# A change to a kernel

A Trainium2 kernel in Tile. Each change is traced through the code before it is run; then its result is given, and at the end why.

## The inputs

From the reference program:

~~~python
D_MODEL = 1024
BATCH = 1
SEQ = 1024
DEPTH = 2
A_HEADS = 4
A_DK = 64
A_DV = 128
B_HEADS = 4
B_DK = 128
B_DV = 128
B_CONV = 5
C_WIDTH = 512
C_CONV = 31
D_HEADS = 8
D_DH = 64
D_GROUPS = ((128, 1), (512, 4), (2048, 16))
REL_BUCKETS = 32
REL_MAX_DIST = 1024
CHUNK = 64
EPS = 1e-6
NEG = -1e30
MIX_EVEN = A_HEADS * A_DV + B_HEADS * B_DV
MIX_ODD = C_WIDTH + D_HEADS * D_DH
B_QKV = B_HEADS * (2 * B_DK + B_DV)
EVEN_SPLITS = (A_HEADS * A_DK, A_HEADS * A_DK, A_HEADS * A_DV, A_HEADS * A_DV, 4 * A_HEADS, B_QKV, 4 * B_HEADS, MIX_EVEN)
ODD_SPLITS = (C_WIDTH, C_WIDTH, D_HEADS * D_DH, D_HEADS * D_DH, D_HEADS * D_DH, MIX_ODD)
EVEN_IN = sum(EVEN_SPLITS)
ODD_IN = sum(ODD_SPLITS)
N_EVEN = (DEPTH + 1) // 2
N_ODD = DEPTH // 2
kernel_name = 'bidir_hybrid_mlstm_gdn_conformer_dilated'
_drawn_inputs = setup_inputs
def setup_inputs(seed: int = 0) -> dict:
    key = jax.random.key(seed)
    ks = jax.random.split(key, 24)
    f32 = jnp.float32
    def nrm(k, shape, sd):
        return jax.random.normal(k, shape, f32) * sd
    forget_b = jnp.linspace(3.0, 6.0, A_HEADS, dtype=f32)
    m_gate_b = jnp.concatenate([nrm(ks[6], (N_EVEN, 2, A_HEADS), 0.1), forget_b + nrm(ks[7], (N_EVEN, 2, A_HEADS), 0.1)], axis=1)
    dt = jnp.exp(jax.random.uniform(ks[8], (N_EVEN, 2, B_HEADS), f32, math.log(1e-3), math.log(1e-1)))
    dt_bias = dt + jnp.log(-jnp.expm1(-dt))
    a_log = jnp.log(jax.random.uniform(ks[9], (N_EVEN, 2, B_HEADS), f32, 1.0, 16.0))
    return {
        'x': nrm(ks[0], (BATCH, SEQ, D_MODEL), 1.0),
        'c': nrm(ks[1], (BATCH, D_MODEL), 1.0),
        'norm_g': 1.0 + nrm(ks[2], (DEPTH, D_MODEL), 0.02),
        'ada_w': nrm(ks[3], (DEPTH, D_MODEL, 3 * D_MODEL), D_MODEL ** -0.5),
        'ada_b': nrm(ks[4], (DEPTH, 3 * D_MODEL), 0.02),
        'ev_w_in': nrm(ks[5], (N_EVEN, D_MODEL, EVEN_IN), D_MODEL ** -0.5),
        'ev_m_gate_b': m_gate_b,
        'ev_dn_dt_bias': dt_bias,
        'ev_dn_a_log': a_log,
        'ev_dn_conv_w': nrm(ks[10], (N_EVEN, B_CONV, B_QKV), B_CONV ** -0.5),
        'ev_m_norm_g': 1.0 + nrm(ks[11], (N_EVEN, A_HEADS * A_DV), 0.02),
        'ev_dn_norm_g': 1.0 + nrm(ks[12], (N_EVEN, B_HEADS * B_DV), 0.02),
        'ev_w_out': nrm(ks[13], (N_EVEN, MIX_EVEN, D_MODEL), MIX_EVEN ** -0.5),
        'od_w_in': nrm(ks[14], (N_ODD, D_MODEL, ODD_IN), D_MODEL ** -0.5),
        'od_dw_w': nrm(ks[15], (N_ODD, C_CONV, C_WIDTH), C_CONV ** -0.5),
        'od_dw_b': nrm(ks[16], (N_ODD, C_WIDTH), 0.02),
        'od_ln_g': 1.0 + nrm(ks[17], (N_ODD, C_WIDTH), 0.02),
        'od_ln_b': nrm(ks[18], (N_ODD, C_WIDTH), 0.02),
        'od_w_out': nrm(ks[19], (N_ODD, MIX_ODD, D_MODEL), MIX_ODD ** -0.5),
        'rel_bias': nrm(ks[20], (REL_BUCKETS, D_HEADS), 0.5),
        'final_g': 1.0 + nrm(ks[21], (D_MODEL,), 0.02),
    }
def setup_inputs(seed=0):
    import zlib
    import numpy as np
    out = dict(_drawn_inputs(seed))
    spreads = {}
    factors = {'norm_g': 3.313,
     'ev_m_norm_g': 8.0,
     'ev_dn_norm_g': 8.0,
     'od_dw_b': 8.0,
     'od_ln_g': 8.0,
     'od_ln_b': 8.0,
     'final_g': 2.746}
    for name, (base, spread) in spreads.items():
        noise = np.random.default_rng([zlib.crc32(name.encode()), seed]).standard_normal(out[name].shape)
        drawn = base * np.exp(spread * noise) if base else spread * noise
        out[name] = jnp.asarray(drawn.astype(out[name].dtype))
    for name, factor in factors.items():
        out[name] = (out[name] * factor).astype(out[name].dtype)
    return out
~~~

## The kernel

This version passes the check below. Parts that the changes do not touch are left out, as marked.

~~~python
from contextlib import ExitStack
import numpy as np
import concourse.bass as bass
import concourse.tile as tile
from concourse import mybir
from concourse.masks import make_identity
from concourse._compat import with_exitstack
F32 = mybir.dt.float32
F32R = mybir.dt.float32r
AF = mybir.ActivationFunctionType
ALU = mybir.AluOpType
AX = mybir.AxisListType
PSUM = bass.MemoryType.PSUM
DRAM = bass.MemoryType.DRAM
P = 128
T = 1024
D = 1024
KT = 8
NCH = 8
# ... lines 20 to 43 left out
def trunk(ctx, tc, x, c, norm_g, ada_w, ada_b, ev_w_in, ev_m_gate_b, ev_dn_dt_bias, ev_dn_a_log,
# ... lines 45 to 47 left out
    def pool(name, bufs, space=None):
# ... lines 49 to 55 left out
    psb = pool("psb", 1, PSUM)
    U = pool("pu", 1).tile([P, 8448], F32, name="U")
    def part_of(t_, off, shape):
        n = 1
        for k in shape:
            n *= k
        ap = t_[:, off:off + n]
        if len(shape) == 2:
            return ap.rearrange("p (a b) -> p a b", b=shape[1])
        if len(shape) == 3:
            return ap.rearrange("p (a b c) -> p a b c", b=shape[1], c=shape[2])
        return ap
    def sl(off, *shape):
        return part_of(U, off, shape)
    def ring(off, n, *shape, of=None):
        size = 1
        for k in shape:
            size *= k
        i = 0
        while True:
            yield part_of(U if of is None else of, off + (i % n) * size, shape)
            i += 1
# ... lines 78 to 85 stand in the diff
        return ap.bitcast(F32)
    def low():
        return tc.high_priority(-100000)
    def behind(ins, first):
        tc.add_manual_dep(ins, first.name, mybir.DependencyInfo(mybir.DependencyClass.NoSync, mybir.DependencyReason.DATA),
# ... lines 91 to 94 left out
    def nm(s):
        uid[0] += 1
        return f"{s}_{uid[0]}"
    def htile(name):
        return wk.tile([P, 512], F32, tag="h", name=nm(name), bufs=3)
    def half(hf):
        return slice(hf * 512, hf * 512 + 512)
    def mm(o, l, r, s, e, shared=False):
        return nc.tensor.matmul(o, lhsT=l, rhs=r, start=s, stop=e, skip_group_check=shared).ins
# ... lines 104 to 107 left out
    diag4 = cst.tile([P, P], F32, name="diag4")
    nc.vector.memset(diag4, 0.0)
    for g in range(4):
        nc.vector.memset(diag4[32 * g:32 * g + 32, 32 * g:32 * g + 32], 1.0)
# ... lines 112 to 116 left out
    def tr(o, i):
        k = i.shape[0]
        nc.tensor.transpose(o, i, ident[:k, :k])
# ... lines 120 to 133 left out
    def load_ada(c0, tag):
        r = []
        for k2 in range(2):
            shape = [P, 4, 256]
            t_ = page(nm("ada"), shape, tag=tag) if tag else next(ada_r)
# ... lines 139 to 142 left out
    b_ = bank("vecps")
    tr(b_[:, 0:P], vst)
# ... lines 145 to 153 left out
    def ada_sum(tiles, name):
        acc = next(acc_r)
        for k in range(KT):
            w_ = tiles[k // 4][:, k % 4, :]
            if k == 0:
                nc.vector.tensor_scalar(out=acc, in0=w_, scalar1=cs[:, 0:1], scalar2=None, op0=ALU.mult)
# ... lines 160 to 167 stand in the diff
        nc.vector.tensor_tensor(out=modc[l][:, b0:b0 + n], in0=ps[:, 0:n], in1=vec[:, C_AB + 24 * l + b0:C_AB + 24 * l + b0 + n], op=ALU.add)
    def fold(l, k0, n):
        nc.vector.scalar_tensor_tensor(out=gs[l][:, k0:k0 + n], in0=modc[l][:, 8 + k0:8 + k0 + n], scalar=1.0,
                                       in1=vec[:, C_NG + 8 * l + k0:C_NG + 8 * l + k0 + n], op0=ALU.add, op1=ALU.mult)
    def token_rms(xt, junk):
        ss = wk.tile([P, 1], F32, tag="ss", name=nm("ss"), bufs=4)
        r = wk.tile([P, 1], F32, tag="rr", name=nm("rr"), bufs=4)
# ... lines 175 to 178 left out
    def to_hT(l, xns, ks, hT):
        hhi, hlo = hT
        for k in ks:
            ps = bank(nm("hps"), tag="B")
            for i, xn in enumerate(xns):
                tr(ps[:, i * P:(i + 1) * P], xn[:, k * P:(k + 1) * P])
            h = htile("h")
# ... lines 186 to 194 left out
    def wsplit(w_ap, name, own=False):
# ... lines 196 to 206 left out
        nc.scalar.copy(out=hi, in_=raw)
# ... lines 208 to 215 left out
    def project(w, hT, name, use):
        for hf in range(2):
            ps = ibank(nm(name))
# ... lines 219 to 223 left out
    ada = [[]]
    for i in range(2):
        load_x(2 * i)
        load_x(2 * i + 1)
        ada[0].append(load_ada(1024 * i, "h"))
    wgr = sl(6656, KT, 32)
# ... lines 230 to 241 left out
            nc.vector.tensor_scalar(out=xts[ti], in0=xts[ti], scalar1=r, scalar2=None, op0=ALU.mult)
    for ti in range(4):
# ... lines 244 to 250 stand in the diff
                          in_=wgr.rearrange("p k (g c) -> p k g c", g=4))
    nc.scalar.copy(out=wghi, in_=zg)
    nc.gpsimd.tensor_tensor(out=wglo, in0=zg, in1=f(wghi), op=ALU.subtract)
    group = [(wghi, wglo)]
    for h in range(2):
        group.append(wsplit(w0[:, 2064 + h * P:2064 + h * P + P], "dk", h == 1))
        if h == 0:
            ada.append([load_ada(c0 + 256, "h") for c0 in (0, 1024)])
    for ti in range(4, 8):
        load_x(ti)
    for g in range(2, 4):
        ada.append([load_ada(c0 + 256 * g, "k" if g == 3 and c0 else None) for c0 in (0, 1024)])
    cwst = sl(7040, P)
# ... lines 264 to 275 left out
    gps = [[], []]
    def first(g, hf):
# ... lines 278 to 284 stand in the diff
    columns(1)
    first(1, 0)
    for ti in range(4, 8):
        scale_x(ti)
    first(0, 1)
    first(1, 1)
    columns(2)
    first(2, 0)
    columns(3)
    first(2, 1)
    first(3, 0)
    first(3, 1)
    cw = cst.tile([P, 60], F32, name="cw")
    b_ = bank("cwps", tag="B")
    tr(b_[:, 0:P], cwst)
# ... lines 300 to 312 left out
    ssq = cst.tile([P, NCH, 4], F32, name="ssq")
    ivr = cst.tile([P, NCH, 4], F32, name="ivr")
    def conv_in():
        xp = page(nm("xp"), (P, T + 4))
# ... lines 317 to 319 left out
    def conv5(xp, cidx, y):
        w_ = lambda j: cw[:, j * 12 + cidx:j * 12 + cidx + 1]
        nc.vector.tensor_scalar(out=y, in0=xp[:, 0:T], scalar1=w_(0), scalar2=None, op0=ALU.mult)
        for j in range(1, 5):
            nc.vector.scalar_tensor_tensor(out=y, in0=xp[:, j:j + T], scalar=w_(j), in1=y, op0=ALU.mult, op1=ALU.add)
        nc.scalar.activation(out=xp[:, 0:T], in_=y, func=AF.Tanh, scale=0.5)
        nc.vector.scalar_tensor_tensor(out=y, in0=xp[:, 0:T], scalar=1.0, in1=y, op0=ALU.add, op1=ALU.mult)
    def conv5s(xp, cidx, y):
        for hf in range(2):
# ... lines 329 to 336 left out
    def squares(b_, ss, q, h):
        junk = wk.tile([P, P], F32, tag="junk", name=nm("junk"))
        for i in range(4):
            nc.scalar.activation(out=junk, in_=b_[:, i * P:(i + 1) * P], func=AF.Square,
                                 accum_out=ss[:, q * 4 + i, h:h + 1])
    def turn(src, q, tag="t"):
        b_ = bank(nm("turn"), tag=tag)
        for i in range(4):
            tr(b_[:, i * P:(i + 1) * P], src[:, (q * 4 + i) * P:(q * 4 + i + 1) * P])
        return b_
# ... lines 347 to 349 left out
    def dn_k(h, xp):
        conv5(xp, 4 + h, kT[h])
        for q in range(2):
            b_ = turn(kT[h], q)
            squares(b_, ssk, q, h)
            t_ = htile("kt")
            nc.scalar.copy(out=t_, in_=b_)
            put_t(kt_d, t_, q, h)
    mac_r = ring(7424, 2, 512)
    g_row = dr.tile([2, D], F32, name="g_row")
    def modulation():
        for l, c0 in ((0, 2048), (0, 2560), (1, 0), (1, 1024), (1, 512), (1, 1536), (1, 2048), (1, 2560)):
            acc = sl(6912, 512)
            for k in range(KT):
                t_ = next(mac_r)
                ld = nc.sync.dma_start(out=t_, in_=ada_w[l, k * P:(k + 1) * P, c0:c0 + 512])
                behind(ld.ins, pace["load"])
                nc.scalar.mul(out=t_ if k else acc, in_=t_, mul=cs[:, k:k + 1])
                if k:
                    nc.gpsimd.tensor_tensor(out=acc, in0=acc, in1=t_, op=ALU.add)
# ... lines 370 to 372 left out
                yield
            with tc.issue_after(pace["mm"]):
# ... lines 375 to 381 stand in the diff
                    nc.vector.tensor_tensor(out=b_, in0=ps[0:1], in1=b_, op=ALU.add)
                    nc.sync.dma_start(out=g_row[l:l + 1, c0 - 2048:c0 - 1536], in_=b_)
        pace["done"] = True
    pace["gen"] = modulation()
    row_r = ring(0, 6, T)
    def rtile(name):
        return next(row_r)
    Pg = rtile("Pg")
    for hf in range(2):
        nc.scalar.activation(out=Pg[:, half(hf)], in_=gps[hf][0], func=AF.Identity, scale=gv[:, 1:2], bias=gv[:, 5:6])
    xps = []
    for h in range(2):
        xp, use = conv_in()
        for hf in range(2):
            use(hf, gps[hf][1 + h])
        xps.append(xp)
    for h in range(2):
        dn_k(h, xps[h])
    for h in range(2, 4):
        xp, use = conv_in()
        in0(2064 + h * P, "dk", use)
        dn_k(h, xp)
# ... lines 404 to 412 left out
        for r_, pos in zip(rst, (0, P - 1)):
# ... lines 414 to 509 left out
    def brow(src, d, ch):
        return src[4 * d:4 * d + 4, ch * P:(ch + 1) * P].rearrange("(o h) l -> o h l", o=1).to_broadcast([P, 4, P])
# ... lines 512 to 514 left out
    def dn_scales():
        nc.vector.tensor_scalar(out=ssk, in0=ssk, scalar1=4.0 * EPS, scalar2=None, op0=ALU.add)
        fl = lambda t_: t_.rearrange("p a b -> p (a b)")
        powh(fl(ivr), fl(ssk), 32, pos=True)
        nc.vector.tensor_scalar(out=ivr, in0=ivr, scalar1=0.5, scalar2=None, op0=ALU.mult)
        rec = cst.tile([P, NCH, 4], F32, name="rec")
        nc.vector.reciprocal(out=rec, in_=ssk)
        for d in range(2):
            nc.vector.tensor_tensor(out=cc[:, :, 4 * d:4 * d + 4], in0=bcol[:, :, 4 * d:4 * d + 4], in1=rec, op=ALU.mult)
        nc.vector.tensor_scalar(out=ncc, in0=cc, scalar1=-1.0, scalar2=None, op0=ALU.mult)
        nc.vector.tensor_tensor(out=ckef, in0=cc, in1=kef, op=ALU.mult)
    def decays(B_, d, ch):
        sel_mask(B_, d)
        for h in range(4):
            nc.scalar.activation(out=B_[:, h, :], in_=B_[:, h, :], func=AF.Exp, bias=ngc[:, ch, 4 * d + h:4 * d + h + 1])
# ... lines 530 to 532 left out
    def etile(tag):
        return wk.tile([P, 4, P], F32, tag=tag, name=nm("E"), bufs=2)
# ... lines 535 to 541 stand in the diff
        nc.sync.dma_start(out=B_, in_=gc_d[:, tcs].rearrange("(o r) l -> o r l", o=1).to_broadcast([P, 8, P]))
        for d in range(2):
            decays(B_[:, 4 * d:4 * d + 4, :], d, ch)
            for h in range(4):
                u = 4 * d + h
# ... lines 547 to 553 stand in the diff
        nc.scalar.copy(out=Nt, in_=ps)
        nc.sync.dma_start(out=nt_d[ch].rearrange("h i j -> i h j"), in_=Nt)
    def dn_inverse(n):
        NL = sl(0, 4160)
        iv_r = ring(4160, 2, 512)
        def iv(shape):
            n = 1
            for k in shape:
                n *= k
            return part_of(next(iv_r)[:, 0:n], 0, shape)
        sq = NL[:, 0:4096].rearrange("p (a b) -> p a b", b=64)
        for d, src in enumerate((nd_d[0], nt_d)):
            for b in range(2):
                bs = slice(64 * b, 64 * b + 64)
# ... lines 568 to 570 left out
        for k in range(30, 0, -1):
            m = 31 - k
            t_ = iv([2, k, m])
            nc.vector.tensor_tensor(out=t_, in0=D2[:, :, 0:k, k:k + 1].to_broadcast([P, 2, k, m]),
                                    in1=D2[:, :, k:k + 1, k + 1:32].to_broadcast([P, 2, k, m]), op=ALU.mult)
            nc.vector.tensor_tensor(out=D2[:, :, 0:k, k + 1:32], in0=D2[:, :, 0:k, k + 1:32], in1=t_, op=ALU.add)
# ... lines 577 to 584 stand in the diff
        lanes4 = [(d, b, slice(64 * d + 32 * b, 64 * d + 32 * b + 32)) for d in range(2) for b in range(2)]
        Z, AT, B = [sl(1024 * i, 32, 32) for i in range(3)]
        for t_, src, j, i in ((Z, xl_d[0], 0, 1), (AT, xl_d[1], 0, 0), (B, xl_d[0], 1, 1)):
# ... lines 588 to 632 stand in the diff
            put_t(vt_d, t_, q, h)
    gcol = cst.tile([P, 8], F32, name="gcol")
# ... lines 635 to 657 left out
        for hf in range(2):
# ... lines 659 to 677 left out
    def mlstm_weights(ch):
        tcs = slice(ch * P, ch * P + P)
        qk = next(qk_r)
        nc.sync.dma_start(out=qk, in_=mqk_d[:, :, tcs].rearrange("a p t -> p a t"))
        Ss = [bank(nm("S"), (P, 2, P), "B") for e in range(2)]
        for q in range(2):
            for e in range(2):
                hp = slice(e * 64, e * 64 + 64)
                mm(Ss[e][:, q, :], qk[hp, 2 + q, :], qk[hp, q, :], True, True)
        for d in range(2):
            E = etile("Em")
            nc.sync.dma_start(out=E, in_=brow(nmu_d, d, ch))
            sel_mask(E, d)
            for h in range(4):
                nc.scalar.activation(out=E[:, h, :], in_=E[:, h, :], func=AF.Exp, bias=acol[:, ch, 4 * d + h:4 * d + h + 1])
            for e in range(2):
                nc.vector.tensor_tensor(out=E[:, e::2, :], in0=Ss[e], in1=E[:, e::2, :], op=ALU.mult)
            nc.sync.dma_start(out=es_d[d, ch], in_=E)
    mmarks = {}
    def mlstm_step(j):
# ... lines 698 to 704 stand in the diff
                nc.sync.dma_start(out=qt, in_=qt_d[d, :, :, tcs].rearrange("q p t -> p q t"))
            v_ = next(mv_r)
            nc.sync.dma_start(out=v_[:, :, 0:P], in_=mv_d[tcs])
            den = wk.tile([P, 2, 2], F32, tag="den", name=nm("den"))
            pss = [bank(nm("num"), (P, 2, P + 1), "B") for e in range(2)]
            for q in range(2):
                for e in range(2):
                    pace["cps"] = mm(pss[e][:, q, :], E[:, 2 * q + e, :], v_[:, 2 * q + e, :],
                                     q == 0 or j == 0, j == 0, q > 0 and j > 0)
            if j > 0:
                for q in (1, 0):
                    for e in range(2):
                        hp = slice(e * 64, e * 64 + 64)
                        pace["cps"] = mm(pss[e][:, q, :], qt[hp, q, :], mC[d][hp, q, :], False, q == 0, q > 0)
            for e in range(2):
                nc.vector.tensor_tensor(out=den[:, e, :], in0=pss[e][:, :, P], in1=flo[:, ch, 4 * d + e:4 * d + 4:2], op=ALU.max)
# ... lines 721 to 727 stand in the diff
            for h in range(4):
                o_ = om[:, h, :]
# ... lines 730 to 735 left out
            nc.sync.dma_start(out=oml_d[ch], in_=om)
            seen1.add(ch)
# ... lines 738 to 744 stand in the diff
                    mC[d] = sl(6144 + 258 * d, 2, P + 1)
                for q in range(2):
# ... lines 747 to 751 left out
    def m_q(j):
        mq = page(nm("mq"), tag="a")
        in0(j * P, "mq", lambda hf, ps: nc.scalar.copy(out=mq[:, half(hf)], in_=ps))
        nc.sync.dma_start(out=mqk_d[j], in_=mq)
        for d in range(2):
            wb = page(nm("wb"), tag="a")
            for e in range(2):
                r_ = 4 * d + 2 * j + e
                nc.sync.dma_start(out=wb[e * 64:e * 64 + 64], in_=wrow_d[r_:r_ + 1].to_broadcast([64, T]))
# ... lines 761 to 763 left out
    def m_k(j):
        mk = page(nm("mk"))
# ... lines 766 to 772 stand in the diff
                nc.vector.tensor_tensor(out=t_.rearrange("p (c h d) -> p c h d", h=2, d=64),
                                        in0=b_.rearrange("p (c h d) -> p c h d", h=2, d=64),
                                        in1=kwf[:, q * 4:q * 4 + 4, h0:h0 + 2].rearrange("p c (h o) -> p c h o", o=1).to_broadcast([P, 4, 2, 64]),
                                        op=ALU.mult)
                nc.sync.dma_start(out=kw_d[d, q * 512:q * 512 + 512, 2 * j:2 * j + 2, :].rearrange("(c p) h d -> p c h d", p=P),
                                  in_=t_.rearrange("p (c h d) -> p c h d", h=2, d=64))
    def m_v(h):
# ... lines 780 to 786 stand in the diff
    VISITS = [0, 7, 1, 6, 2, 5, 3, 4]
    def mlstm(j):
        for ch in VISITS[0:4] if j == 0 else VISITS[2 * j + 2:2 * j + 4]:
# ... lines 790 to 808 stand in the diff
    def dn_step(j):
        for d in range(2):
            ch = j if d == 0 else NCH - 1 - j
            tcs = slice(ch * P, ch * P + P)
            u8 = slice(4 * d, 4 * d + 4)
            fb, sb = slice(64 * d, 64 * d + 64), slice(64 - 64 * d, 128 - 64 * d)
            Y = next(Y_r)
            nc.gpsimd.memset(Y[sb, :, fb], 0.0)
            for b in range(2):
                bs = slice(b * 64, b * 64 + 64)
                nc.sync.dma_start(out=Y[bs, :, bs], in_=xl_d[d][d, b, ch].rearrange("h j i -> j h i"))
            aux = next(aux_r)
            nc.sync.dma_start(out=aux[fb, 0], in_=xl_d[1 - d][d, d, ch].rearrange("h j i -> j h i"))
            nc.sync.dma_start(out=aux[fb, 1], in_=nd_d[d, ch, :, fb, sb].rearrange("h j i -> j h i"))
            ps = bank(nm("T1"), (P, 4, 64), "t")
            for h in range(4):
                mm(ps[sb, h, :], aux[fb, 1, h, :], aux[fb, 0, h, :], True, True)
            nc.scalar.copy(out=aux[sb, 0], in_=ps[sb])
            ps = bank(nm("T2"), (P, 4, 64), "t")
            for h in range(4):
                mm(ps[fb, h, :], aux[sb, 0, h, :], Y[sb, h, sb], True, True)
            nc.scalar.copy(out=Y[fb, :, sb], in_=ps[fb])
# ... lines 831 to 837 stand in the diff
                for h in range(4):
# ... lines 839 to 845 stand in the diff
                B_ = Bs[d]
                nc.sync.dma_start(out=at_d[1 - d, ch], in_=Bs[1 - d])
            vv = next(vv_r)
            nc.sync.dma_start(out=vv, in_=vt_d[tcs])
            if j > 0:
                ps = bank(nm("kS"), (P, 4, P), "A")
                for h in range(4):
                    mm(ps[:, h, :], kT[h][:, tcs], Sst[d][:, h, :], True, True)
# ... lines 854 to 856 left out
            ps = bank(nm("Yr"), (P, 4, P), "A")
            for h in range(4):
                mm(ps[:, h, :], Y[:, h, :], vv[:, h, :], True, True)
            for h in range(4):
                nc.scalar.mul(out=vv[:, h, :], in_=ps[:, h, :], mul=cc[:, ch, 4 * d + h:4 * d + h + 1])
            bc4 = lambda t_: t_[:, ch, u8].rearrange("p (h o) -> p h o", o=1).to_broadcast([P, 4, P])
            if j < NCH - 1:
                ke = next(ke_r)
                nc.sync.dma_start(out=ke, in_=kt_d[tcs])
                v2 = next(v2_r)
# ... lines 867 to 873 stand in the diff
                    pe_ = posE[:, ch, 4 * d + h:4 * d + h + 1]
                    if ch in seen2:
                        nc.vector.scalar_tensor_tensor(out=o_[:, h, :], in0=pq[:, h, :], scalar=pe_, in1=o_[:, h, :],
                                                       op0=ALU.mult, op1=ALU.add)
                    else:
                        nc.scalar.mul(out=o_[:, h, :], in_=pq[:, h, :], mul=pe_)
            if j < NCH - 1:
                pS = bank(nm("dS"), (P, 4, P), "A")
# ... lines 882 to 895 stand in the diff
                nc.vector.tensor_tensor(out=o_, in0=ps, in1=o_, op=ALU.add)
            else:
                nc.scalar.copy(out=o_, in_=ps)
            seen2.add(ch)
        return last
    def load_wout(w, gate, tags="h" * 16):
        his, los = [], []
        for k in range(KT):
            raw = wk.tile([P, D], F32, tag="wraw", name=nm("woraw"))
            nc.sync.dma_start(out=raw, in_=w[k * P:(k + 1) * P, :])
            for i, g_ in enumerate(gate):
# ... lines 907 to 910 left out
            nc.scalar.copy(out=hi, in_=raw)
# ... lines 912 to 915 left out
    def mix_split(m, n):
        hi = wk.tile([P, KT, P], F32R, tag="whi", name=nm("mhi"))
        lo = wk.tile([P, KT, P], F32R, tag="wlo", name=nm("mlo"))
        nc.scalar.copy(out=hi[:, 0:n], in_=m)
        nc.vector.tensor_tensor(out=lo[:, 0:n], in0=m, in1=f(hi[:, 0:n]), op=ALU.subtract)
        return [(hi[:, k, :], lo[:, k, :]) for k in range(n)]
    def out_tile(parts, wo, use):
        his, los = wo
        for hf in range(2):
            ps = ibank(nm("y"))
            s_ = half(hf)
            for k, (hi, lo) in enumerate(parts):
                mm(ps, hi, his[k][:, s_], k == 0, False)
                mm(ps, hi, los[k][:, s_], False, False)
                mm(ps, lo, his[k][:, s_], False, k == KT - 1)
# ... lines 931 to 933 left out
    nc.vector.tensor_scalar(out=ssq, in0=ssq, scalar1=4.0 * EPS, scalar2=128.0, op0=ALU.add, op1=ALU.mult)
    nc.vector.reciprocal(out=rq2, in_=ssq)
    powh(rqs.rearrange("p a b -> p (a b)"), ssq.rearrange("p a b -> p (a b)"), 32)
# ... lines 937 to 943 stand in the diff
            nc.scalar.activation(out=junk, in_=src[h // 4][:, h % 4, :], func=AF.Square, scale=128.0 ** -0.5,
                                 accum_out=ss[:, 0, h:h + 1])
# ... lines 946 to 949 left out
        g_ = page(nm("g"), (P, 8, P))
# ... lines 951 to 960 stand in the diff
        return g_
# ... lines 962 to 965 left out
    xo_r = ring(0, 6, D)
    def out0(ti, pool_, after):
        if pool_ is None:
            xt = page(nm("x"))
        else:
            xt = next(xo_r)
# ... lines 972 to 977 left out
        for t in after:
# ... lines 979 to 981 left out
        r = token_rms(xt, m_.rearrange("p a b -> p (a b)") if pool_ is None else sl(6144, D))
# ... lines 983 to 987 left out
    def half1(hf):
        r = []
        for ti in range(4 * hf, 4 * hf + 4):
            if ti not in kept:
                xt = next(xo_r)
# ... lines 993 to 998 left out
    for step, n in ((dn_step, 0), (m_k, 0), (m_k, 1), (gate_chunk, 0), (dn_step, 1), (mlstm, 0), (gate_chunk, 1), (dn_step, 2),
                    (gate_chunk, 2), (mlstm, 1), (dn_step, 3), (gate_chunk, 3), (mlstm, 2), (gate_chunk, 4), (gate_chunk, 5),
# ... lines 1001 to 1017 stand in the diff
        out0(ti, U, after)
    hT1[0] = alloc_hT(1, ("a", "k"))
    half1(0)
    for ti, after in ((5, (7,)), (6, ()), (7, ())):
        out0(ti, U, after)
# ... lines 1023 to 1028 left out
    nc.sync.dma_start(out=sn[0:8], in_=seen.to_broadcast([8, N1 + N23]))
    rb = sl(7168, 8)[0:32]
    nc.sync.dma_start(out=rb, in_=rel_bias)
    for a0, n in ((0, N1), (N1, N23)):
        b_ = bank(nm("rbps"))
        mm(b_[0:8, 0:n], rb, oh[0:32, a0:a0 + n], True, True)
# ... lines 1035 to 1039 left out
    for g, (a0, n) in enumerate(((0, N1), (N1, N23))):
# ... lines 1041 to 1050 left out
    b_ = bank("cw1ps")
# ... lines 1052 to 1059 left out
    def glu(cidx):
        u_ = page(nm("gbt"))
        xp = page(nm("xp31"), tag="h")
        wb, wa = [wsplit(w1[:, c0 + cidx * P:c0 + cidx * P + P], "g") for c0 in (512, 0)]
        for hf in range(2):
# ... lines 1065 to 1076 left out
    def conv31s(cidx, xp):
        y = us[cidx]
        for t0 in (0, 512):
            for d, w_ in taps(cidx):
                lo, hi = max(t0, -d), min(t0 + 512, T - d)
                if d == 0:
                    nc.scalar.activation(out=y[:, lo:hi], in_=xp[:, lo:hi], func=AF.Identity, scale=w_,
                                         bias=vec[:, C_DWB + cidx:C_DWB + cidx + 1])
                else:
                    t_ = htile("cv")[:, 0:hi - lo]
                    nc.scalar.mul(out=t_, in_=xp[:, lo + d:hi + d], mul=w_)
                    nc.gpsimd.tensor_tensor(out=y[:, lo:hi], in0=y[:, lo:hi], in1=t_, op=ALU.add)
    def conv31(cidx, xp):
        y = us[cidx]
        for d, w_ in taps(cidx):
            lo, hi = max(0, -d), min(T, T - d)
            if d == 0:
                nc.vector.tensor_scalar(out=y, in0=xp, scalar1=w_, scalar2=vec[:, C_DWB + cidx:C_DWB + cidx + 1],
                                        op0=ALU.mult, op1=ALU.add)
            else:
                nc.vector.scalar_tensor_tensor(out=y[:, lo:hi], in0=xp[:, lo + d:hi + d], scalar=w_, in1=y[:, lo:hi],
                                               op0=ALU.mult, op1=ALU.add)
    def layer_norm():
        sms = []
        for hf in range(2):
            s_ = half(hf)
            sm = htile("sm")
# ... lines 1104 to 1106 left out
            sms.append(sm)
# ... lines 1108 to 1114 stand in the diff
        for hf in range(2):
            s_ = half(hf)
            sq = [htile("sq") for i in range(2)]
            for i in range(4):
                nc.scalar.activation(out=sq[min(i, 1)], in_=us[i][:, s_], func=AF.Square)
# ... lines 1120 to 1126 stand in the diff
            nc.scalar.activation(out=rs, in_=rs, func=AF.Exp, scale=-0.5)
            for i in range(4):
                u_ = us[i][:, s_]
                nc.vector.tensor_tensor(out=u_, in0=u_, in1=rs, op=ALU.mult)
                th = htile("th")
# ... lines 1132 to 1138 left out
    def qkv(p_):
# ... lines 1140 to 1143 left out
        own = [slice(64 * e, 64 * e + 64) for e in range(2)]
        def use_q(hf, ps):
            s_ = half(hf)
            for e in range(2):
                hp, op = own[e], own[1 - e]
# ... lines 1149 to 1163 left out
        b_ = ibank(nm("vps"), (P, 4, P))
        tr(b_[0:64, 0, :], vT_[:, 0:64])
        tr(b_[0:64, 1, :], vT_[:, 960:1024])
        nc.scalar.copy(out=v1[0:64, 0:9:8, :], in_=b_[0:64, 0:2, :])
        for j0, n in ((1, 4), (5, 3)):
            b_ = ibank(nm("vps"), (P, 4, P))
            for j in range(n):
                o_ = 64 + (j0 + j - 1) * P
                tr(b_[:, j, :], vT_[:, o_:o_ + P])
            nc.scalar.copy(out=v1[:, j0:j0 + n, :], in_=b_[:, 0:n, :])
        for q in range(2):
            b_ = ibank(nm("vps"), (P, 4, P))
            for j in range(4):
                i = q * 4 + j
                tr(b_[:, j, :], r4(vT_)[:, i // 2, (i % 2) * P:(i % 2) * P + P])
            nc.scalar.copy(out=v2[:, q * 4:q * 4 + 4, :], in_=b_)
        return Q, K, KL, v1, v2
    def attention(p_, t_in):
        Q, K, KL, v1, v2 = t_in
        bias = sl(4608, 2, 640)
        for e in range(2):
            for g, (b0, n) in enumerate(((0, 256), (256, 384))):
                nc.sync.dma_start(out=bias[:, e, b0:b0 + n],
                                  in_=z_d[g, 2 * p_ + e, 0:P * 512].rearrange("(q l) -> q l", l=512)[:, 127:127 + n])
# ... lines 1188 to 1194 stand in the diff
            pss = [bank(nm("sc"), tag="A") for e in range(2)]
            for e in range(2):
                mm(pss[e][:, c0:c1], Q[e][:, q1], K[e][:, k1], True, False)
                mm(pss[e][:, 256:512], r4(Q[e])[:, i // 2, q2], r4(K[e])[:, i // 2, :], False, False, True)
            for e in range(2):
                hp = slice(64 * e, 64 * e + 64)
                mm(pss[e][:, 256:512], r4(Q[e])[hp, i // 2, q2], r4(KL)[hp, i // 2, :], False, False, True)
                mm(pss[e][:, c0:c1], Q[e][hp, q1], KL[hp, k1], False, True)
            for e in range(2):
                hp = slice(64 * e, 64 * e + 64)
                ps = pss[e]
                pt = wk.tile([P, 512], F32, tag=("E", "Em")[e], name=nm("pt"), bufs=2)
                PT = next(PT_r)
                mn1, mn2 = o2[:, 0, 130 + e:131 + e], o2[:, 1, 130 + e:131 + e]
                x1_, x2_ = pt[:, c0:c1], pt[:, 256:512]
                g0_ = 256 + (1 - hb) * P
# ... lines 1211 to 1216 left out
                tb = bank(nm("pT"), (P, 4, P), "B")
# ... lines 1218 to 1332 left out
    def load_acc(ti, pool_=None):
# ... lines 1334 to 1339 left out
    def add_out(ti, ms, k0, bank_=ibank):
        his, los = wo
        for hf in range(2):
# ... lines 1343 to 1353 left out
    for ti in range(EARLY):
# ... lines 1355 to 1358 left out
    for hf in range(2):
        s_ = half(hf)
        nc.vector.tensor_tensor(out=m7[:, s_], in0=m7[:, s_], in1=oT[:, s_], op=ALU.mult)
        nc.scalar.copy(out=m7hi[:, s_], in_=m7[:, s_])
        nc.vector.tensor_tensor(out=m7lo[:, s_], in0=m7[:, s_], in1=f(m7hi[:, s_]), op=ALU.subtract)
    for ti in range(EARLY):
# ... lines 1365 to 1378 left out
        b_ = next(pf)
        for hf in range(2):
# ... lines 1381 to 1387 left out
        for hf in range(2):
            nc.sync.dma_start(out=out[0, rows1(ti), half(hf)], in_=b_[:, half(hf)])
    for late, early in zip(range(EARLY, 8), ((0,), (1, 2), (3,), ())):
        load_acc(late, pf)
        add_out(late, load_mix(late) + last(late), 0)
        for ti in early:
# ... lines 1394 to 1412 left out
    for i, (shape, dtype) in enumerate(_OUTS):
# ... lines 1414 to 1419 left out
~~~

## The check

Each version is built for the chip and then run in the instruction-level simulator with its race detector on. The run must end, and the outputs must be finite and agree with the reference within bounds. A version can fail by a data race, a semaphore race, a deadlock, NaN or inf, wrong values, a read of memory that it has not written, or a refusal by the build. The simulator fills memory that was never written with NaN and refuses most reads of bytes that still belong to an earlier tile. Tile gives a tile its slot at its first write; tiles of one tag take their slots in the order in which the code first writes them, while other ready work may be reordered; a deadlock over slots is found when the kernel is built. The race detector takes semaphore waits and drains, with what follows from them, as order. Queue order serves between TensorE's matmuls and transposes, except in the row-tile case below; on another engine it does not order a compute instruction's write after an earlier compute instruction's read, whatever the distance. It also counts as data races, when nothing orders them, two engines on one PSUM bank and 32-partition quadrant, reads included; two matmuls from different row tiles of one tiling mode into one bank and quadrant; and two Pool instructions in which different Q7 cores both read or both write the same 16 partitions, the cores being counted from each operand's start partition. A wait on an engine's compute instruction covers its earlier compute instructions. Most reads of SBUF or PSUM bytes last written under another tensor's name are refused, padding included.

## Change 1, to the kernel above

~~~diff
--- before.py
+++ after.py
@@ -78,8 +78,9 @@
     PAGES = {"h": 16, "a": 8, "k": 4, "b": 3}
     def page(name, shape=(P, T), dt=F32, tag="b"):
         return pg.tile(list(shape), dt, tag=tag, name=name, bufs=PAGES[tag])
+    BANKS = {"t": 1, "A": 2, "B": 2, "C": 1}
     def bank(name, shape=(P, 512), tag="t"):
-        return psb.tile(list(shape), F32, tag=tag, name=name, bufs=2)
+        return psb.tile(list(shape), F32, tag=tag, name=name, bufs=BANKS[tag])
     def ibank(name, shape=(P, 512)):
         return psi.tile(list(shape), F32, tag="in", name=name)
     def f(ap):
@@ -160,8 +161,8 @@
             else:
                 nc.vector.scalar_tensor_tensor(out=acc, in0=w_, scalar=cs[:, k:k + 1], in1=acc, op0=ALU.mult, op1=ALU.add)
         return acc
-    def ada_cols(l, acc, b0):
-        ps = bank(nm("adaps"), tag="B")
+    def ada_cols(l, acc, b0, tag="t"):
+        ps = bank(nm("adaps"), tag=tag)
         n = acc.shape[1] // P
         for b in range(n):
             mm(ps[:, b:b + 1], acc[:, b * P:(b + 1) * P], one, True, True)
@@ -244,7 +245,7 @@
         scale_x(ti)
     def columns(g):
         for tiles, b0 in zip(ada[g], (2 * g, 8 + 2 * g)):
-            ada_cols(0, ada_sum(tiles, "ada"), b0)
+            ada_cols(0, ada_sum(tiles, "ada"), b0, "B")
         fold(0, 2 * g, 2)
     columns(0)
     nc.vector.tensor_copy(out=zg.rearrange("p k (g c) -> p k g c", g=4)[:, :, :, 0:8],
@@ -278,7 +279,7 @@
         ks = range(2 * g, 2 * g + 2)
         to_hT(0, xts[hf * 4:hf * 4 + 4], ks, hT[hf])
         if g == 0:
-            gps[hf] = [ibank(nm("first")) if hf == 0 and i < 2 else bank(nm("first"), tag="tAA"[i] if hf else "t") for i in range(len(group))]
+            gps[hf] = [ibank(nm("first")) if hf == 0 and i < 2 else bank(nm("first"), tag="CAA"[i] if hf else "t") for i in range(len(group))]
         for w_, ps in zip(group, gps[hf]):
             prod(ps, w_, hT[hf], ks)
     first(0, 0)
@@ -375,7 +376,7 @@
                 if c0 < 2048:
                     ada_cols(l, acc, c0 // P)
                 else:
-                    ps = bank(nm("gps"), tag="B")
+                    ps = bank(nm("gps"))
                     mm(ps[0:1], one, acc, True, True)
                     b_ = htile("grow")[0:1]
                     nc.sync.dma_start(out=b_, in_=ada_b[l:l + 1, c0:c0 + 512])
@@ -535,7 +536,7 @@
     n_r, nt_r = ring(0, 4, 8, P), ring(4096, 2, 4, P)
     def dn_system(ch):
         tcs = slice(ch * P, ch * P + P)
-        KK = bank(nm("KK"), (P, 4, P), "B")
+        KK = bank(nm("KK"), (P, 4, P), "A")
         for h in range(4):
             mm(KK[:, h, :], kT[h][:, tcs], kT[h][:, tcs], True, True)
         B_ = next(n_r)
@@ -547,7 +548,7 @@
                 nc.vector.scalar_tensor_tensor(out=B_[:, u, :], in0=KK[:, h, :], scalar=ncc[:, ch, u:u + 1],
                                                in1=B_[:, u, :], op0=ALU.mult, op1=ALU.mult)
             nc.sync.dma_start(out=nd_d[d, ch].rearrange("h j i -> j h i"), in_=B_[:, 4 * d:4 * d + 4, :])
-        ps = bank(nm("NT"), (P, 4, P), "A")
+        ps = bank(nm("NT"), (P, 4, P), "C")
         for h in range(4):
             tr(ps[:, h, :], B_[:, 4 + h, :])
         Nt = next(nt_r)
@@ -577,8 +578,9 @@
         nc.vector.memset(NL[:, 0:4096:65], 1.0)
         lane = lambda t_: t_.rearrange("d b c h j i -> (d b c h) (j i)")
         nc.sync.dma_start(out=lane(xl_d[0]), in_=NL[:, 0:4096])
+        tr_r = ring(4160, 3, 8, 64)
         for q in range(8):
-            r_ = iv([8, 64])
+            r_ = next(tr_r)
             nc.scalar.copy(out=r_, in_=sq[:, :, q * 8:q * 8 + 8].rearrange("p a b -> p b a"))
             nc.sync.dma_start(out=lane(xl_d[1])[:, q * 512:(q + 1) * 512], in_=r_.rearrange("p a b -> p (a b)"))
         part = lambda t_, d, b, j, i: t_[d, b].rearrange("c h j i -> j (c h) i")[32 * j:32 * j + 32, :, 32 * i:32 * i + 32]
@@ -588,45 +590,49 @@
             for d, b, g_ in lanes4:
                 nc.sync.dma_start(out=t_[g_], in_=part(src, d, b, j, i))
         VT = sl(3072, 4, 8, 32)
-        zd_r = ring(4096, 4, 4, 4, 32)
-        own = diag4.rearrange("p (o g i) -> p o g i", o=1, g=4).to_broadcast([P, 4, 4, 32])
-        spread = lambda ap: ap.rearrange("p u (o i) -> p u o i", o=1).to_broadcast([P, 4, 4, 32])
-        for ch in range(NCH):
-            u4 = slice(4 * ch, 4 * ch + 4)
-            ZD, GD = next(zd_r), next(zd_r)
-            nc.vector.tensor_tensor(out=ZD, in0=spread(Z[:, u4, :]), in1=own, op=ALU.mult)
-            ps = bank(nm("iG"), (P, 4, 32), "B")
-            for h in range(4):
-                mm(ps[:, h, :], ZD[:, h].rearrange("p g i -> p (g i)"), AT[:, 4 * ch + h, :], True, True)
+        ZD, GD = sl(4096, 8, 4, 32), sl(5120, 8, 4, 32)
+        own = diag4.rearrange("p (o g i) -> p o g i", o=1, g=4).to_broadcast([P, 8, 4, 32])
+        spread = lambda ap: ap.rearrange("p u (o i) -> p u o i", o=1).to_broadcast([P, 8, 4, 32])
+        def first_product(r):
+            nc.vector.tensor_tensor(out=ZD, in0=spread(Z[:, 8 * r:8 * r + 8, :]), in1=own, op=ALU.mult)
+            ps = bank(nm("iG"), (P, 8, 32), "A")
+            for u in range(8):
+                mm(ps[:, u, :], ZD[:, u].rearrange("p g i -> p (g i)"), AT[:, 8 * r + u, :], True, True)
+            return ps
+        ps = first_product(0)
+        for r in range(4):
             nc.vector.tensor_tensor(out=GD, in0=spread(ps), in1=own, op=ALU.mult)
-            ps = bank(nm("iV"), (P, 4, 32), "A")
-            for h in range(4):
-                mm(ps[:, h, :], GD[:, h].rearrange("p g i -> p (g i)"), B[:, 4 * ch + h, :], True, True)
-            nc.scalar.copy(out=Z[:, u4, :], in_=ps)
-            ps = bank(nm("iT"), (P, 4, 32), "t")
-            tr(ps.rearrange("p g j -> p (g j)"), Z[:, u4, :].rearrange("p h i -> p (h i)"))
-            nc.scalar.copy(out=VT[:, :, ch, :], in_=ps)
+            if r < 3:
+                ps = first_product(r + 1)
+            pv = bank(nm("iV"), (P, 8, 32), "C")
+            for u in range(8):
+                mm(pv[:, u, :], GD[:, u].rearrange("p g i -> p (g i)"), B[:, 8 * r + u, :], True, True)
+            nc.scalar.copy(out=Z[:, 8 * r:8 * r + 8, :], in_=pv)
+            pt_ = bank(nm("iT"), (P, 2, 4, 32), "C")
+            for c_ in range(2):
+                tr(pt_[:, c_].rearrange("p g j -> p (g j)"), Z[:, 8 * r + 4 * c_:8 * r + 4 * c_ + 4, :].rearrange("p h i -> p (h i)"))
+            nc.scalar.copy(out=VT[:, :, 2 * r:2 * r + 2, :], in_=pt_.rearrange("p c g j -> p g c j"))
         for d, b, g_ in lanes4:
             nc.sync.dma_start(out=part(xl_d[0], d, b, 0, 1), in_=Z[g_])
         for h in range(4):
             nc.sync.dma_start(out=xl_d[1][:, :, :, h, 32:64, 0:32].rearrange("d b c i j -> i (d b c) j"),
                               in_=VT[32 * h:32 * h + 32].rearrange("p g c j -> p (g c) j"))
     qT_d = dr.tile([4, P, T], F32, name="qT_d")
-    def dn_q(h, tags="tB"):
+    def dn_q(h):
         xp, use = conv_in()
         in0(1552 + h * P, "dq", use)
         y = page(nm("qT"))
-        (conv5s if h in (3,) else conv5)(xp, h, y)
+        conv5(xp, h, y)
         nc.sync.dma_start(out=qT_d[h], in_=y)
         for q in range(2):
-            squares(turn(y, q, tags[q]), ssq, q, h)
+            squares(turn(y, q), ssq, q, h)
     def dn_v(h):
         xp, use = conv_in()
         in0(2576 + h * P, "dv", use)
         y = page(nm("vT"))
-        (conv5s if h in (2,) else conv5)(xp, 8 + h, y)
+        conv5(xp, 8 + h, y)
         for q in range(2):
-            b_ = turn(y, q, "tt"[q])
+            b_ = turn(y, q)
             t_ = htile("vt")
             nc.vector.tensor_tensor(out=t_.rearrange("p (c d) -> p c d", d=P), in0=b_.rearrange("p (c d) -> p c d", d=P),
                                     in1=ivr[:, q * 4:q * 4 + 4, h:h + 1].to_broadcast([P, 4, P]), op=ALU.mult)
@@ -698,7 +704,7 @@
         for d in range(2):
             ch = j if d == 0 else NCH - 1 - j
             tcs = slice(ch * P, ch * P + P)
-            E = etile("E")
+            E = etile("Em")
             nc.sync.dma_start(out=E, in_=es_d[d, ch])
             if j > 0:
                 qt = next(qt_r)
@@ -721,7 +727,7 @@
                 nc.vector.scalar_tensor_tensor(out=den[:, e, :], in0=pss[e][:, :, P], scalar=-1.0, in1=den[:, e, :],
                                                op0=ALU.mult, op1=ALU.max)
             nc.vector.reciprocal(out=den, in_=den)
-            om = etile("Em")
+            om = next(om_r)
             if ch in seen1:
                 nc.sync.dma_start(out=om, in_=oml_d[ch])
             mmarks[j] = pace["cps"]
@@ -738,7 +744,7 @@
             if j < NCH - 1:
                 kw = next(kw_r)
                 nc.sync.dma_start(out=kw, in_=kw_d[d, tcs])
-                ps = bank(nm("Cps"), (P, 2, P + 1), "t")
+                ps = bank(nm("Cps"), (P, 2, P + 1), "B")
                 for h in range(4):
                     mm(ps[(h % 2) * 64:(h % 2) * 64 + 64, h // 2, :], kw[:, h, :], v_[:, h, :], True, True)
                 if j == 0:
@@ -766,7 +772,7 @@
         in0(256 + j * P, "mk", lambda hf, ps: nc.scalar.mul(out=mk[:, half(hf)], in_=ps, mul=0.125))
         nc.sync.dma_start(out=mqk_d[2 + j], in_=mk)
         for q in range(2):
-            b_ = turn(mk, q, "tB"[q])
+            b_ = turn(mk, q)
             for d in range(2):
                 t_ = htile("kw")
                 h0 = 4 * d + 2 * j
@@ -780,7 +786,7 @@
         vT = page(nm("vT"), tag="a")
         in0(512 + h * P, "mv", lambda hf, ps: nc.scalar.copy(out=vT[:, half(hf)], in_=ps))
         for q in range(2):
-            b_ = turn(vT, q, "tB"[q])
+            b_ = turn(vT, q)
             t_ = htile("mv")
             nc.scalar.copy(out=t_, in_=b_)
             put_t(mv_d, t_, q, h)
@@ -790,19 +796,20 @@
             mlstm_weights(ch)
         mlstm_step(j)
     def dn_lanes(n):
-        dn_scales()
         for ch in range(NCH):
             dn_system(ch)
         dn_inverse(0)
-    for step, n in ((m_v, 0), (m_v, 1), (dn_lanes, 0), (dn_q, 0), (dn_v, 0), (m_v, 2), (dn_q, 1), (m_q, 0), (dn_v, 1), (m_v, 3),
-                    (dn_q, 2), (m_q, 1), (dn_v, 2), (dn_q, 3), (dn_v, 3)):
+    dn_scales()
+    for step, n in ((m_v, 0), (m_v, 1), (dn_q, 0), (dn_v, 0), (dn_lanes, 0), (m_v, 2), (m_v, 3), (m_q, 0), (m_q, 1),
+                    (dn_q, 1), (dn_v, 1), (dn_q, 2), (dn_v, 2), (dn_q, 3), (dn_v, 3)):
         step(n)
     qt_pg, mv_pg, qk_pg, dq_pg = [page(n_, (P, 1032), tag="a") for n_ in ("qtkw", "mvc", "qkc", "dqc")]
     qt_r, kw_r, qk_r = ring(0, 2, 2, P, of=qt_pg), ring(512, 2, 4, 64, of=qt_pg), ring(0, 2, 4, P, of=qk_pg)
     mv_r, dq_r = ring(0, 2, 4, P + 1, of=mv_pg), ring(0, 2, 4, P, of=dq_pg)
     nc.gpsimd.memset(part_of(mv_pg, 0, (8, P + 1))[:, :, P:P + 1], 1.0)
     Sst = [None, None]
-    Y_r, aux_r, vv_r, ke_r, v2_r = [ring(1024 * i, 2, *sh) for i, sh in enumerate(((4, P), (2, 4, 64), (4, P), (4, P), (4, P)))]
+    Y_r, ke_r, v2_r, vv_r = [ring(1024 * i, 2, 4, P) for i in range(4)]
+    aux_r, om_r = ring(5120, 1, 2, 4, 64), ring(5632, 1, 4, P)
     ogd = [page(f"ogd{q}", (P, 2, 4, P), tag="a") for q in range(4)]
     at_d = dr.tile([2, NCH, P, 4, P], F32, name="at_d")
     seen2 = set()
@@ -831,7 +838,7 @@
             qc = next(dq_r)
             nc.sync.dma_start(out=qc, in_=qT_d[:, :, tcs].rearrange("h p t -> p h t"))
             if ch in seen2:
-                B_ = etile(("E", "Em")[d])
+                B_ = etile("E")
                 nc.sync.dma_start(out=B_, in_=at_d[d, ch])
             else:
                 ps = bank(nm("KQ"), (P, 4, P), "t")
@@ -839,7 +846,7 @@
                     mm(ps[:, h, :], kT[h][:, tcs], qc[:, h, :], True, True)
                 Bs = {}
                 for d_ in (d, 1 - d):
-                    B_ = Bs[d_] = etile(("E", "Em")[d_])
+                    B_ = Bs[d_] = etile("E")
                     nc.sync.dma_start(out=B_, in_=brow(gc_d, d_, ch))
                     decays(B_, d_, ch)
                     nc.vector.tensor_tensor(out=B_, in0=B_, in1=ps, op=ALU.mult)
@@ -867,7 +874,7 @@
                 nc.vector.tensor_tensor(out=v2, in0=ps, in1=bc4(ckef), op=ALU.mult)
             o_ = ogd[ch // 2][:, ch % 2]
             if j > 0:
-                pq = bank(nm("qS"), (P, 4, P), "t")
+                pq = bank(nm("qS"), (P, 4, P), "C")
                 for h in range(4):
                     mm(pq[:, h, :], qc[:, h, :], Sst[d][:, h, :], True, True)
                 for h in range(4):
@@ -882,14 +889,14 @@
                 for h in range(4):
                     mm(pS[:, h, :], ke[:, h, :], v2[:, h, :], True, True)
                 if j == 0:
-                    Sst[d] = sl(5120 + 512 * d, 4, P)
+                    Sst[d] = sl(4096 + 512 * d, 4, P)
                     nc.vector.tensor_copy(out=Sst[d], in_=pS)
                 else:
                     for h in range(4):
                         nc.vector.scalar_tensor_tensor(out=Sst[d][:, h, :], in0=Sst[d][:, h, :],
                                                        scalar=eglb[:, 4 * d + h, ch:ch + 1], in1=pS[:, h, :],
                                                        op0=ALU.mult, op1=ALU.add)
-            ps = bank(nm("o"), (P, 4, P), "t")
+            ps = bank(nm("o"), (P, 4, P), "C")
             for h in range(4):
                 last = mm(ps[:, h, :], B_[:, h, :], vv[:, h, :], True, True)
             if j > 0:
@@ -937,7 +944,7 @@
     def mix0(ti, early=False):
         ss = wk.tile([P, 2, 8], F32, tag="hss", name=nm("hss"))
         junk = wk.tile([P, P], F32, tag="junk", name=nm("junk"))
-        om = htile("om").rearrange("p (h d) -> p h d", h=4) if early else etile("E")
+        om = htile("om").rearrange("p (h d) -> p h d", h=4)
         nc.sync.dma_start(out=om, in_=oml_d[ti])
         src = [om, ogd[ti // 2][:, ti % 2]]
         for h in range(8):
@@ -951,10 +958,10 @@
         nc.sync.dma_start(out=g_, in_=mix_d[:, :, ti * P:(ti + 1) * P].rearrange("c p t -> p c t"))
         for i in range(2):
             i4 = slice(4 * i, 4 * i + 4)
-            n_ = etile("Em")
+            n_ = htile("n").rearrange("p (h d) -> p h d", h=4)
             nc.gpsimd.tensor_tensor(out=n_, in0=src[i],
                                     in1=ss[:, 1, i4].rearrange("p (h o) -> p h o", o=1).to_broadcast([P, 4, P]), op=ALU.mult)
-            b_ = bank(nm("nT"), (P, 4, P), "A")
+            b_ = bank(nm("nT"), (P, 4, P), "t")
             for h in range(4):
                 tr(b_[:, h, :], n_[:, h, :])
             nc.vector.tensor_tensor(out=g_[:, i4, :], in0=b_, in1=g_[:, i4, :], op=ALU.mult)
@@ -1001,17 +1008,19 @@
                     (dn_step, 4), (mlstm, 3)):
         step(n)
     half_done = gate_pair(6)
-    for step, n in ((mlstm, 4), (dn_step, 5), (mlstm, 5), (dn_step, 6), (mlstm, 6), (dn_step, 7), (mlstm, 7)):
-        step(n)
     assert next(pace["gen"], None) is None and pace.get("done")
+    mlstm(4)
     with tc.issue_after(half_done):
         g0 = [sl(7424 + 512 * i, 512) for i in range(2)]
         for i in range(2):
             nc.sync.dma_start(out=g0[i], in_=g_row[0:1, half(i)].to_broadcast([P, 512]))
         mixed.append(mix0(3, True))
         wo = load_wout(ev_w_out[0], g0)
-        for ti, after in ((3, (4,)), (4, (2,)), (2, (1,))):
+    for j, ti, after in ((5, 3, (4,)), (6, 4, (2,)), (7, 2, (1,))):
+        dn_step(j)
+        with tc.issue_after(half_done):
             out0(ti, None, after)
+        mlstm(j)
     fold(1, 0, 8)
     hT1 = [None, None]
     for ti, after in ((1, (0, 5)), (0, (6,))):
@@ -1108,7 +1117,7 @@
         yield
         for hf in range(2):
             s_ = half(hf)
-            b_ = bank(nm("mean"), tag="t")
+            b_ = bank(nm("mean"), tag="C")
             mm(b_, ones, sms[hf], True, True)
             for i in range(4):
                 nc.vector.tensor_tensor(out=us[i][:, s_], in0=us[i][:, s_], in1=b_, op=ALU.subtract)
@@ -1120,7 +1129,7 @@
                 if i:
                     nc.gpsimd.tensor_tensor(out=sq[0], in0=sq[0], in1=sq[1], op=ALU.add)
             yield
-            v_ = bank(nm("var"), tag="t")
+            v_ = bank(nm("var"), tag="C")
             mm(v_, ones, sq[0], True, True)
             rs = htile("rstd")
             nc.scalar.activation(out=rs, in_=v_, func=AF.Ln, bias=epsc)
@@ -1188,7 +1197,7 @@
         for i in range(8):
             c0, c1 = (64, 256) if i == 0 else (0, 192) if i == 7 else (0, 256)
             hb = i % 2
-            ob = bank(nm("ob"), (P, 2, 2, 64), "t")
+            ob = bank(nm("ob"), (P, 2, 2, 64), "tC"[hb])
             o2 = wk.tile([P, 2, 132], F32, tag="o2", name=nm("o2"))
             q1, k1 = slice(i * P, i * P + P), slice(i * P - 64 + c0, i * P - 64 + c1)
             q2 = slice(hb * P, hb * P + P)
~~~

### Trace

1. Hunks in order.
 - `BANKS`: per-tag bufs t 1, A 2, B 2, C 1 instead of 2 each for t, A, B.
 - `ada_cols` takes a tag, default t; `columns` passes "B".
 - `gps` for hf 1: "CAA" for "tAA". Modulation `gps` bank: B to t.
 - `KK` B to A; `NT` A to C.
 - `dn_inverse`: `tr_r` at U 4160, three of 512; four rounds of eight u, one ZD, one GD, banks A, C, C.
 - `dn_q`, `dn_v`, `m_k`, `m_v`: `turn` on t; `conv5` everywhere.
 - `mlstm_step`: E tag Em, `om` from `om_r`, `Cps` on B.
 - `dn_scales()` runs before the steps; `dn_lanes` after `dn_v` 0; U rings re-laid.
 - `dn_step`: `B_` on E for both directions; `qS`, `o` on C; `Sst` at 4096.
 - `mix0`: `om`, `n_` from `htile`, `nT` on t.
 - The assert and output work move ahead of `dn_step(5)`; `out0` is interleaved.
 - `mean`, `var` on C; `ob` on "tC"[hb].

2. PSUM space. The tags come to 1+2+2+1 = 6 banks. Before, three tags of two gave 6 as well, so the total with `psi` does not move. New shapes: (P,8,32) is 256 fp32 = 1 KiB and (P,2,4,32) is 1 KiB, each inside a 2 KiB bank, the limit that the Trainium skill's PSUM page gives one matmul. Every printed tag is a key of `BANKS`.

3. Does the long-lived `gps` set starve a tag? hf 0 takes two ibanks and one t; hf 1 takes C, A, A. They live until `Pg` and `use(hf, gps[hf][1 + h])`. Printed users in between: `hps` on B, `columns` on B, `cwps` on B. A default t in `columns` would have waited for a bank whose release is further on, but `"B"` is passed there. The generator `modulation()`, which now uses t, is created only after the `first` calls. Closed by the "B" argument.

4. Tags with one slot, counting live tiles in code order.
 - t: `turn` ends with its reader in each q loop. `T1` is copied to `aux[sb, 0]` before `T2` is written; `T2` is copied to Y before `KQ`; `KQ` ends at the second multiply in `for d_ in (d, 1 - d)`. One at a time.
 - C in `dn_step`: `pq` is fully read by the four scalar or vector operations into `o_`, then `o` is written. Those readers need nothing from `o`, so no cycle.
 - C in `dn_system`: `NT` is copied to `Nt` at once.
 - B in `mlstm_step`: two `pss`, then `Cps` as the third. `Cps` needs a `pss` freed; the `pss` readers feed `den` and `om`, and none of these needs `Cps`. Next `pss` follow. No cycle.

5. `dn_inverse` rounds. Round 0: `first_product(0)` writes ZD from Z[0:8], then eight matmuls to A. GD = `spread(ps)*own`, reading one PSUM input only. Then `first_product(1)` overwrites ZD after its matmul readers (Tile tracks U), in the second A bank. `pv` on C is copied to Z[0:8]; `pt_` on C follows that read. Two transposes of Z[0:4] and Z[4:8], each [128,128], land in 128-column halves. VT[:, :, 0:2, :] is (P,4,2,32) and the source, rearranged to p g c j, is (P,4,2,32). Round 2 uses Z[16:24], VT chunks 4 and 5. Round 3 issues no further product and fills chunks 6 and 7. Every u from 0 to 31 is covered once. Does an early `first_product(r + 1)` read a Z already replaced? It reads 8(r+1) upward, while the copy writes 8r to 8r+8: disjoint.

6. U layout there. NL 0–4160, `tr_r` 4160–5696; afterwards VT 3072–4096, ZD 4096–5120, GD 5120–6144. Modulation's `acc` begins at 6912. No overlap at the same time, and reuse in sequence is of the same tensor name with tracked dependencies.

7. U layout in the step phase. Y 0–1024, ke 1024–2048, v2 2048–3072, vv 3072–4096, `Sst` 4096–5120, aux 5120–5632 (2·4·64 = 512), om 5632–6144, `mC` 6144–6660, acc 6912–7424, mac 7424–8448. All disjoint. `om` has a single copy: d 1 writes it only after the DMA `out=oml_d[ch]` of d 0 has read it, which Tile serialises. Its first touch is a DMA fill if `ch in seen1`; otherwise the writing lines are left out, and they wrote a fresh tile under the old code too.

8. E slots, bufs 2. At j 0, d 0 takes two E: one goes out to `at_d`, the other serves the `o` matmuls. d 1 takes two more after these release; nothing of d 0 needs d 1. From j 4, `ch in seen2` takes one each. Em holds the `mlstm_weights` and `mlstm_step` tiles, each ended within its direction. No cycle.

9. Moved `dn_scales`: reads `ssk` (filled by `dn_k`), `bcol`, `kef`. It ran inside the same loop before, ahead of the first `dn_v`, and only m_v 0 and 1 stood before it. `dn_v` 0 reads `ivr`, now earlier written. `dn_lanes` still precedes every `dn_step`.

10. Is a chunk mixed before both directions have finished it? Chunk c completes at step max(c, 7−c).
 - `mix0(3, True)` follows `mlstm(4)` and `dn_step(4)`: chunk 3 done at 4.
 - `out0(3, None, (4,))` after `dn_step(5)`: chunk 4 done at 4.
 - `out0(4, None, (2,))` after `dn_step(6)`, with `mlstm(5)` behind it: chunk 2 done at 5.
 - `out0(2, None, (1,))` after `dn_step(7)`, with `mlstm(6)` behind: chunk 1 done at 6.
 - Chunks 0 and 5 come after `mlstm(7)`.
 The order holds with no spare step, and it holds.

11. Moved assert. A `yield` gives None, so the test rests on `pace["done"]`. The lines that advance the generator are left out; if it still needed advances by `dn_step` or `mlstm` 5–7 to finish, the assert would fire. `g0` at 7424–8448 replaces mac ground only after it in code order. Not decidable from the printed lines; no printed line shows such an advance.

12. `mix0` on h, three slots: `om`, then two `n_`. `om` ends after i 0, each `n_` after its transposes. Page order g3, x3, g4, x4, g2, x2, g1 is the old order, and `dn_step`/`mlstm` take no printed b page. So the kept pages do not gain a competitor.

13. `ob` t for even i, C for odd i. `mean` and `var` also use C; each is read before its next yield or by operations independent of attention, so a wait for C resolves. Neighbouring `ob` tiles keep different banks.

14. Weighing: no printed access lacks an order, a writer or space. The riskiest new access is `mix0(1)` ahead of `mlstm(7)`, closed by `mlstm(6)` at the previous trip. The residual doubts are the unseen advances of the generator and unseen default-t banks. The forecast is that the check is met.

Verdict before the run: it passes the check (chance of passing: 77 in 100).

### Result

The version passed the check. It also gave the right result on a Trainium2 chip.

## Why change 1 passed

A near version read memory that it had not written, or went out of bounds:

~~~text
RuntimeError: Attempt to read data for sbuf tensor ivr_664 (id: 101) accessed memory that's uninitialized
~~~

From that version to this one:

~~~diff
--- before.py
+++ after.py
@@ -623,5 +623,5 @@
         in0(1552 + h * P, "dq", use)
         y = page(nm("qT"))
-        (conv5s if h in (3,) else conv5)(xp, h, y)
+        conv5(xp, h, y)
         nc.sync.dma_start(out=qT_d[h], in_=y)
         for q in range(2):
@@ -631,5 +631,5 @@
         in0(2576 + h * P, "dv", use)
         y = page(nm("vT"))
-        (conv5s if h in (2,) else conv5)(xp, 8 + h, y)
+        conv5(xp, 8 + h, y)
         for q in range(2):
             b_ = turn(y, q)
@@ -797,8 +797,8 @@
         mlstm_step(j)
     def dn_lanes(n):
-        dn_scales()
         for ch in range(NCH):
             dn_system(ch)
         dn_inverse(0)
+    dn_scales()
     for step, n in ((m_v, 0), (m_v, 1), (dn_q, 0), (dn_v, 0), (dn_lanes, 0), (m_v, 2), (m_v, 3), (m_q, 0), (m_q, 1),
                     (dn_q, 1), (dn_v, 1), (dn_q, 2), (dn_v, 2), (dn_q, 3), (dn_v, 3)):
@@ -810,5 +810,5 @@
     Sst = [None, None]
     Y_r, ke_r, v2_r, vv_r = [ring(1024 * i, 2, 4, P) for i in range(4)]
-    aux_r, om_r = ring(5120, 2, 2, 4, 64), ring(6660, 1, 4, P)
+    aux_r, om_r = ring(5120, 1, 2, 4, 64), ring(5632, 1, 4, P)
     ogd = [page(f"ogd{q}", (P, 2, 4, P), tag="a") for q in range(4)]
     at_d = dr.tile([2, NCH, P, 4, P], F32, name="at_d")
~~~

The easiest break is the moved loop order. Change 1 puts `(dn_q, 0), (dn_v, 0)` ahead of `(dn_lanes, 0)`, and `dn_v` multiplies by `ivr[:, q * 4:q * 4 + 4, h:h + 1]`. The printed lines that write `ivr`, the `powh` call and the halving after it, stand in `dn_scales`. The near version still called `dn_scales()` as the first line of `dn_lanes`, so `dn_v` 0 came before the first write. Its message, a read of uninitialized sbuf tensor `ivr_664`, names exactly that tensor; that the reader was `dn_v` 0 is likely, since the message gives no instruction. The passing version calls `dn_scales()` above the loop. `ssk` is already filled there by the four `dn_k` calls, so `ivr` is written before any `dn_v`. The unchanged kernel was protected by order too: `(dn_lanes, 0)` stood before `(dn_v, 0)`. The rule, that a version can fail by a read of memory that it has not written, comes from the check's text and the message.

The near version also had `om_r` at `ring(6660, 1, 4, P)`, columns 6660 to 7172, across modulation's `acc` at 6912 to 7424. Its effect was not run. The passing line puts `om` at 5632 to 6144, clear of `acc`.

The trace in hindsight. Step 9 decided it: it places `dn_scales` before `dn_v` 0 and finds `ivr` "now earlier written". Step 7 closed another place where the near version differs, with `om` at 5632–6144 and `acc` from 6912.

Step 10 is false in "no spare step": chunk 5 is complete at step 5 but mixed after step 7, and chunk 4's `dn_step` part, done at step 4, is mixed after `dn_step(5)`. Its conclusion stands.

Step 14 picked `mix0(1)` as riskiest; the near run showed the `ivr` order was.

Step 11's generator advances, step 13's readers of `ob`, and step 3's unseen bank users rested on left-out lines. The pass settles that the assert holds and that no slot deadlock arose.

To carry over. When steps of a build-time list are reordered, find for each moved reader which step writes its tensor first; a helper called inside a later step, like `dn_scales` inside `dn_lanes`, must move with the reader.
